# A change to a kernel

A Trainium2 kernel in raw Bass. Each change is traced through the code before it is run; then its result is given, and at the end why.

## The inputs

From the reference program:

~~~python
D_MODEL = 1024
BATCH = 1
SEQ = 512
DEPTH = 1
CHUNK = 64
POOL_WIDTH = 1024
POOL_WINDOWS = (2, 4, 8, 16)
POOL_GROUPS = len(POOL_WINDOWS)
POOL_GROUP_WIDTH = POOL_WIDTH // POOL_GROUPS
HGRN_WIDTH = 1024
HGRN_EXPAND = 128
HGRN_HEADS = HGRN_WIDTH // HGRN_EXPAND
HGRN_HEAD_V = HGRN_WIDTH // HGRN_HEADS
MIX_WIDTH = POOL_WIDTH + HGRN_WIDTH
IN_WIDTH = 2 * POOL_WIDTH + 4 * HGRN_WIDTH
EPS = 1e-6
N_BRANCH = 4
BRANCH_WIDTH = 512
Q_BLOCK = 128
GM_GROUPS = 4
GM_CHUNK = 128
GM_GROUP_DIM = BRANCH_WIDTH // GM_GROUPS
DSA_HEADS = 4
DSA_HEAD_DIM = BRANCH_WIDTH // DSA_HEADS
DSA_LATENT = 128
IDX_HEADS = 4
IDX_DIM = 64
TOPK_MAX = 256
CONV_WIDTH = 3
FOX_HEADS = 4
FOX_HEAD_DIM = BRANCH_WIDTH // FOX_HEADS
W = BRANCH_WIDTH
IN_SPLITS = (
    W, W, W,
    W, DSA_LATENT, IDX_HEADS * IDX_DIM, IDX_DIM, IDX_HEADS, W,
    W, W, W, W,
    W, W, W, FOX_HEADS, W,
    N_BRANCH * D_MODEL,
)
IN_WIDTH_2 = sum(IN_SPLITS)
_drawn_inputs = setup_inputs
def setup_inputs(seed=0):
    out = dict(first_inputs(seed))
    for name, value in second_inputs(seed + 1).items():
        if name != "x":
            out[name + "_2"] = value
    return out
def setup_inputs(seed=0):
    import zlib
    import numpy as np
    out = dict(_drawn_inputs(seed))
    spreads = {}
    factors = {'ada_b': 4.162,
     'pool_scale': 5.148,
     'hgrn_norm_w': 4.024,
     'norm_post_w': 3.37,
     'gm_ln_g_2': 21.889,
     'gm_ln_b_2': 51.127,
     'gm_b_s_2': 10.353,
     'dsa_kv_g_2': 8.0,
     'fox_b_f_2': 29.96}
    for name, (base, spread) in spreads.items():
        noise = np.random.default_rng([zlib.crc32(name.encode()), seed]).standard_normal(out[name].shape)
        drawn = base * np.exp(spread * noise) if base else spread * noise
        out[name] = __import__('jax').numpy.asarray(drawn.astype(out[name].dtype))
    for name, factor in factors.items():
        out[name] = (out[name] * factor).astype(out[name].dtype)
    return out
~~~

## The kernel

This version passes the check below. Parts that the changes do not touch are left out, as marked.

~~~python
import numpy as np
import concourse.bass as bass
from concourse import mybir
from contextlib import ExitStack
P = 128
S = 512
TT = S // P
D = 1024
KT = D // P
HEADS = 8
C = 64
NC = S // C
EPS = 1e-6
U = 1024
RING = 5
# ... lines 16 to 24 left out
ORDER = [u for u in FETCH if u[0] == "fk"]
# ... lines 26 to 32 left out
for kind in ("bs", "bq", "av", "au", "az"):
# ... lines 34 to 36 left out
for kind in ("dq", "dk", "dv", "bz", "dz"):
# ... lines 38 to 40 left out
ORDER += [("w2", j) for j in range(8)]
ADA = ("ada", "gate_ada")
FETCH += ORDER[KT:]
UNIT = {u: n for n, u in enumerate(ORDER)}
USED = [u for u in ORDER if u[0] not in ADA]
STEP = {u: k for k, u in enumerate(USED)}
ADA_RING = 8
# ... lines 48 to 50 left out
WIDTH = {"fk": 7 * P, "pw": 512, "bs": 2 * SIDE}
TOKEN_UNITS = {"i": 4, "wo": 8, "bs": 4, "av": 4, "dv": 4, "w2": 4}
# ... lines 53 to 60 left out
BY_DVE = ("gp", "gh", "pw", "az", "bz", "cz", "dz", "cx", "cb", "br", "w2")
GATE_ORDER = [u for u in USED if u[0] in GATES]
RESULT = {}
FREED = []
_freed = {"act": 0, "dve": 0}
for _kind, _j in USED:
    _per = TOKEN_UNITS.get(_kind, 1)
    if _j % _per:
        continue
    RESULT[_kind, _j // _per] = len(FREED)
    if _kind == "fk" and _j:
        continue
# ... lines 73 to 82 left out
HALVES = [0, 1, 2, 4, 8, 16, 32, 64]
NL = len(HALVES)
_first = STEP["q", 4]
LEVEL_AT = {USED[_first + n]: m for m, n in enumerate([*range(0, 16, 2), 20, 22, 24, 26, 28, 29, 30, 31])}
WIDEN_AT = {USED[STEP[u] + 1]: m for u, m in LEVEL_AT.items()}
assert len(LEVEL_AT) == len(WIDEN_AT) == 2 * NL and STEP["q", 7] < _first + 20 and USED[_first + 33] == ("gh", 0)
B = 32
NS = NL - 2
LEVEL_BANKS = {}
# ... lines 92 to 99 left out
HEAD_AT = {u: n for n, u in enumerate([("gh", j) for j in range(8)] + [("wo", 0), ("wo", 1)])}
# ... lines 101 to 113 left out
TOPK_STEPS = [3, 3, 3, 0, 2, 2, 1, 1, 1, 1, 1, 1] + 15 * [2]
# ... lines 115 to 119 left out
TOGETHER = {("wo", 15): 4, ("bs", 2): 3, ("w2", 7): 2}
# ... lines 121 to 123 left out
def topk_rounds(slot):
    if slot not in range(len(TOPK_STEPS)):
        return []
    first = sum(TOPK_STEPS[:slot])
    return [(1 + i // ROUNDS, i % ROUNDS) for i in range(first, min(first + TOPK_STEPS[slot], 3 * ROUNDS))]
# ... lines 129 to 133 left out
for _name, _n in (("c", 8), ("ada_b", 16), ("pre_w", 8), ("pool_scale", 8), ("lb", 8), ("nw", 1),
                  ("conv_w", 12)):
    PAR[_name] = slice(_at, _at + _n)
    _at += _n
NPAR = _at
def program(nc, dram, out):
    f32, f32r, bf16, i32 = mybir.dt.float32, mybir.dt.float32r, mybir.dt.bfloat16, mybir.dt.int32
    ALU, ACT, AX = mybir.AluOpType, mybir.ActivationFunctionType, mybir.AxisListType
    with ExitStack() as ctx:
# ... lines 143 to 162 left out
        gate_post = at("gate_post", R_GP, [P, D])
# ... lines 164 to 178 left out
        def cols(n):
# ... lines 180 to 182 left out
        ss_h, rstd_h, ss_kv, rstd_kv, ss_o, rstd_o = (cols(n) for n in (4, 4, 4, 4, 8, 8))
        top_max, top_neg, row_sum, row_inv = cols(32), cols(32), cols(32), cols(32)
        bn, bn_mean, rstd_v, cum_q, idx_w, top8, bf_col, pick_f, forget_tok = (
            cols(n) for n in (24, 8, 4, 16, 16, 8, 1, 8, 16))
        x_in = at("x_in", R_V, [P, TT, D])
        ada_raw = [at("ada_raw0", R_K, [P, ADA_RING // 2, U]), at("ada_raw1", R_B, [P, ADA_RING // 2, U])]
        turn_x = at("turn_x", R_H, [P, TT, P])
        squares = at("squares", R_G, [P, D])
# ... lines 191 to 194 left out
        junk = at("junk", R_X, [P, D])
# ... lines 196 to 204 left out
        values = at("values", R_V, [P, TT, D])
# ... lines 206 to 224 left out
        x_again = at("x_again", R_V, [P, TT, D])
        x2_at = at("x2", R_B, [P, TT, D])
        x2 = [x2_at[:, t, :] for t in range(TT)]
        gate_row = at("gate_row", R_HT + 16384, [P, D])
        post_row = at("post_row", R_HT + 20480, [P, D])
        kv_row = at("kv_row", R_H + 8192, [P, P])
        norm_row = at("norm_row", R_H, [P, D])
        x2_normed = at("x2_normed", R_K, [P, TT, D])
        left_squares, y_squares = at("left_squares", R_X, [P, TT, S]), at("y_squares", R_X + 4096, [P, S])
        first_hi, first_lo = at("first_hi", R_G, [P, U], f32r), at("first_lo", R_G + 4096, [P, U], f32r)
        x2_squares = at("x2_squares", R_H + 4096, [P, D])
# ... lines 236 to 274 left out
        final_row = at("final_row", R_K, [P, D])
        assert M + 33024 <= nc.sbuf_usable_end, (M, nc.sbuf_usable_end)
        acc = [ctx.enter_context(nc.psum_tensor(f"acc{n}", [P, S], f32)) for n in range(4)]
        side = [ctx.enter_context(nc.psum_tensor(f"side{n}", [P, S], f32)) for n in range(4)]
        def sem(name):
            return ctx.enter_context(nc.semaphore(name))
# ... lines 281 to 287 left out
        unit_used = sem("unit_used")
        freed = {"act": sem("freed_act"), "dve": sem("freed_dve")}
# ... lines 290 to 313 left out
        left_squared = sem("left_squared")
        tiles_made, f_heads_made = sem("tiles_made"), sem("f_heads_made")
        x2_rstd, x2_norm_made, x2T_made, h2_hi_made, h2_made = (
            sem(n) for n in ("x2_rstd", "x2_norm_made", "x2T_made", "h2_hi_made", "h2_made"))
        small_rows, up_here, spatial_here, masked = sem("small_rows"), sem("up_here"), sem("spatial_here"), sem("masked")
        lat_rstd, lat_made, idxT_made, idxT_copied = sem("lat_rstd"), sem("lat_made"), sem("idxT_made"), sem("idxT_copied")
        dots_made, relu_made, cut_made = sem("dots_made"), sem("relu_made"), sem("cut_made")
        relu_used, sel_made = sem("relu_used"), sem("sel_made")
        latq_made, latq_copied = sem("latq_made"), sem("latq_copied")
        logits_made, max_made, exp_made, probs_made = sem("logits_made"), sem("max_made"), sem("exp_made"), sem("probs_made")
        turned, bank2_read, summed, bank3_read = (
            sem(n) for n in ("turned", "bank2_read", "summed", "bank3_read"))
        bn_made, bn_rstd, v_made, mixed_made, mixed_read = (
            sem(n) for n in ("bn_made", "bn_rstd", "v_made", "mixed_made", "mixed_read"))
        y_final, y_hi_made, y_made = sem("y_final"), sem("y_hi_made"), sem("y_made")
        fgt_made, fgt_abs, fgt_ln, fgt_sum, fgt_hi, fgt_ready = (
# ... lines 330 to 335 stand in the diff
            by, n = FREED[result]
            eng.wait_ge(freed[by], n)
        def wait_read(eng, use):
            copies, n = banks_read(use)
            eng.wait_ge(level_copied if copies == "level" else outer_copied, n)
        def wait_tile(eng, end, t):
            if t < TT - 1:
                eng.wait_ge(tiles_made, (TT - 1) * GROUP_ENDS.index(end) + t + 1)
            else:
                eng.wait_ge(unit_used, STEP[end] + 1)
        def split_at(k):
            if USED[k] == ("bs", 0):
                return first_hi[:, :], first_lo[:, :]
            return w_hi[:, k % SPLITS, :], w_lo[:, k % SPLITS, :]
        def ada_tile(j):
            return ada_raw[j % ADA_RING // 4][:, j % 4, :]
        def gate_e(n):
            return silu_e[:, :] if n < 16 else silu_e2[:, :]
        def level_view(tile, half):
            return tile.rearrange("p (n w) -> p n w", w=2 * half)
        block = ctx.enter_context(nc.Block())
        @block.sync
        def _(sp):
            for kind, j in FETCH:
                if kind == "x":
                    sp.dma_start(x_in[:, j, :], dram["x"][j * P:(j + 1) * P, :]).then_inc(x_here[j], 16)
                    continue
                if kind == "ada":
                    last = j - ADA_RING
                    if last >= 0:
                        sp.wait_ge(ada_summed, ada_count("ada", last))
                        if last == 3:
                            sp.wait_ge(mod_summed, 2)
                    sp.dma_start(ada_tile(j), dram["ada"][j, :, :]).then_inc(ada_in[j % ADA_RING], 16)
                    continue
                n = UNIT[kind, j]
                if n >= RING:
                    last = ORDER[n - RING]
                    if last[0] == "gate_ada":
                        sp.wait_ge(ada_summed, ada_count(*last))
                    else:
                        sp.wait_ge(lo_made, STEP[last] + 1)
                if kind == "gate_ada":
                    src = dram["ada_w"][j * P:(j + 1) * P, 2 * D:3 * D]
                else:
                    src = dram[kind][j if kind != "wo" else j // 8 * 8 + wo_pair(j), :, :]
                width = WIDTH.get(kind, U)
                sp.dma_start(raw[:, n % RING, 0:width], src).then_inc(raw_in[n % RING], 16)
            out_tiles = out.rearrange("(t p) d -> p t d", p=P)
            for t in range(TT):
                sp.wait_ge(left_made, t + 1)
                sp.wait_ge(out_made, t + 1)
                sp.dma_start(out_tiles[:, t, :], x2[t]).then_inc(stored, 16)
            sp.wait_ge(stored, 16 * TT)
        @block.gpsimd
        def _(pool):
# ... lines 392 to 417 left out
            def window_sums(g):
# ... lines 419 to 422 left out
                for r in range(g + 1):
                    dst, shift = sums[r % 2], 1 << r
                    reach += shift
                    ins = nc.gpsimd.tensor_tensor(out=dst[:, :, reach:], in0=src[:, :, reach:],
                                                  in1=src[:, :, reach - shift:16 + S - shift], op=ALU.add)
# ... lines 428 to 439 left out
            pool.wait_ge(unit_used, STEP["gh", 7] + 1)
# ... lines 441 to 447 left out
            for o, name in enumerate(("w_uk", "w_uv")):
# ... lines 449 to 462 left out
            pool.wait_ge(unit_used, STEP["br", 2 * KT - 1] + 1)
            pool.dma_start(final_row[:, :], dram["final_g"].partition_broadcast(P)).then_inc(final_here, 16)
        @block.scalar
        def _(act):
# ... lines 467 to 471 left out
            def split_hi(k):
                kind, j = USED[k]
                n, width = UNIT[kind, j], WIDTH.get(kind, U)
                act.wait_ge(raw_in[n % RING], 16 * (n // RING + 1))
                if k >= SPLITS and (kind, j) != ("bs", 0):
                    act.wait_ge(unit_used, k - SPLITS + 1)
                nc.scalar.activation(split_at(k)[0][:, 0:width], raw[:, n % RING, 0:width], ACT.Copy)\
# ... lines 479 to 486 left out
            def rstd_of_x(t):
                then(nc.scalar.activation(rstd[:, t:t + 1], ss[:, t:t + 1], ACT.Ln, scale=1.0 / D, bias=EPS))
# ... lines 489 to 498 left out
            def copy_xT(kt):
                act.wait_ge(xT_made, kt) if kt < 7 else act.wait_ge(x7_made, 1)
                nc.scalar.activation(hT_full[:, kt, :], (acc + side)[kt][:, :], ACT.Copy).then_inc(xT_copied, 1)
# ... lines 502 to 518 left out
            def copy_out(dst, result, by, **more):
                nc.scalar.activation(dst, acc[result % 4][:, :], ACT.Copy, **more).then_inc(by, 1)
            def enter_second_block():
                def square_y(t):
                    wait_tile(act, ("wo", 15), t)
                    nc.scalar.activation(y_squares[:, :], acc[(RESULT["wo", 1] + t) % 4][:, :], ACT.Square,
                                         accum_out=ss_y[:, 4 + t:5 + t]).then_inc(y_squared, 1)
                def rstd_of_y(t):
                    act.wait_ge(y_squared, t + 1)
                    then(nc.scalar.activation(rstd_y[:, t:t + 1], ss_y[:, 4 + t:5 + t], ACT.Ln, scale=1.0 / D,
                                              bias=ss_y[:, 8 + t:9 + t]))
                    nc.scalar.activation(rstd_y[:, t:t + 1], rstd_y[:, t:t + 1], ACT.Exp, scale=-0.5).then_inc(y_rstd, 1)
                def rstd_of_x2(t):
                    act.wait_ge(x2_made, t + 1)
                    then(nc.scalar.activation(x2_squares[:, :], x2[t], ACT.Square, accum_out=ss_h[:, t:t + 1]))
                    then(nc.scalar.activation(rstd_h[:, t:t + 1], ss_h[:, t:t + 1], ACT.Ln, scale=1.0 / D, bias=EPS))
                    nc.scalar.activation(rstd_h[:, t:t + 1], rstd_h[:, t:t + 1], ACT.Exp, scale=-0.5).then_inc(x2_rstd, 1)
                def upper_h2(t):
                    for n in (2 * t, 2 * t + 1):
                        act.wait_ge(x2T_made, n + 1)
                        half = n % 2
                        nc.scalar.activation(hT_hi[:, 4 * half:4 * half + 4, t * P:(t + 1) * P],
# ... lines 541 to 562 left out
            def side_slot(slot):
# ... lines 564 to 569 left out
                for s in SUM_AT.get(slot, []):
                    if s % 4 == 3:
# ... lines 572 to 577 left out
                        else:
                            tok = slice((q % TT) * P, (q % TT + 1) * P)
                            nc.scalar.activation(y_raw["d"][:, :, tok], side[3][:, :].rearrange("p (h s) -> p h s", s=P),
# ... lines 581 to 623 left out
            def copy_outer(m):
                act.wait_ge(scores_made, m + 1)
                pair, l = m // NL, m % NL
                if l == NS:
                    ps = side[LEVEL_BANKS[m][0] % 4]
                    for b in (0, 2):
                        ins = nc.scalar.activation(blocks(attn[pair], b, b + 1),
                                                   ps[b * B:(b + 1) * B, :].rearrange("p (n s) -> p n s", s=B), ACT.Copy)
# ... lines 632 to 640 left out
            for k, (kind, j) in enumerate(USED):
# ... lines 642 to 653 left out
                if g is not None:
                    act.wait_ge(d_made, g + 1)
                    if g:
                        act.wait_ge(unit_used, STEP["pw", g - 1] + 1)
# ... lines 658 to 672 left out
                if (kind, j) not in EARLIER and (kind, j) not in GROUP_ENDS and k >= KT:
                    act.wait_ge(unit_used, k + 1)
                if (kind, j) == ("fk", KT - 1):
                    for h in range(HEADS - 1):
                        if h < HEADS - 2:
                            act.wait_ge(f_heads_made, h + 1)
                        else:
                            act.wait_ge(unit_used, k + 1)
                        nc.scalar.activation(forget_g[:, h, :], (acc + side)[h][:, :], ACT.Exp, scale=-1.0)\
                            .then_inc(freed["act"] if h < 4 else side_f_read, 1)
                if kind == "f":
                    nc.scalar.activation(forget_g[:, j, :], acc[RESULT[kind, j] % 4][:, :], ACT.Exp, scale=-1.0)\
                        .then_inc(freed["act"], 1)
                if kind == "q":
                    nc.scalar.activation(queries[:, j, :], acc[RESULT[kind, j] % 4][:, :], ACT.Copy)\
                        .then_inc(freed["act"], 1)
                if kind == "u":
                    if j >= 2:
                        act.wait_ge(d_lo_made, j // 2)
                    nc.scalar.activation(u_pad[:, j % 2, 16:], acc[RESULT[kind, j] % 4][:, :], ACT.Copy)\
                        .then_inc(freed["act"], 1)
# ... lines 694 to 701 left out
                if (kind, j % 4) == ("i", 3):
                    act.wait_ge(d_lo_made, 4)
                    for t in range(TT):
                        r = RESULT["i", j // 4] + t
                        wait_tile(act, (kind, j), t)
                        nc.scalar.activation(values[:, t, (j // 4) * S:(j // 4 + 1) * S], acc[r % 4][:, :], ACT.Copy)\
                            .then_inc(freed["act"], 1)
# ... lines 709 to 714 left out
                if (kind, j) == ("wo", 7):
                    for t in range(TT):
                        r = RESULT["wo", 0] + t
                        wait_tile(act, (kind, j), t)
                        nc.scalar.activation(y_left[:, t, :], acc[r % 4][:, :], ACT.Copy).then_inc(freed["act"], 1)
# ... lines 720 to 726 left out
                if (kind, j) == ("bs", 3):
                    for t in range(TT):
                        wait_tile(act, (kind, j), t)
                        nc.scalar.activation(side_tok[:, t, :], acc[(RESULT["bs", 0] + t) % 4][:, 0:SIDE], ACT.Copy)\
                            .then_inc(freed["act"], 1)
# ... lines 732 to 792 left out
                if kind == "ga":
                    if j >= 2:
                        wait_freed(act, RESULT["br", (j - 2) // 2] + j % 2)
                    nc.scalar.activation(sig[:, j % 2, :], acc[r % 4][:, :], ACT.Sigmoid).then_inc(freed["act"], 1)
# ... lines 797 to 801 left out
                if (kind, j) == ("w2", 3):
                    for t in range(TT):
                        wait_freed(act, RESULT["w2", 0] + t)
                        nc.scalar.activation(h_squares[:, t, :], x2[t][:, 0:S], ACT.Square, accum_out=ss_o[:, t:t + 1])\
                            .then_inc(h_sq, 1)
                if (kind, j) == ("w2", 7):
                    act.wait_ge(left_scaled, 1)
                    for t in range(TT):
                        wait_freed(act, RESULT["w2", 1] + t)
# ... lines 811 to 820 left out
        def _(dve):
# ... lines 822 to 826 left out
            def add_ada(kind, j):
# ... lines 828 to 834 left out
                else:
                    nc.vector.scalar_tensor_tensor(out=gate_post[:, :], in0=raw[:, n % RING, :], scalar=silu_c[:, j:j + 1],
                                                   in1=gate_post[:, :], op0=ALU.mult, op1=ALU.add).then_inc(ada_summed, 1)
# ... lines 838 to 878 left out
            def split_lo(k):
                kind, j = USED[k]
                n, width = UNIT[kind, j], WIDTH.get(kind, U)
# ... lines 882 to 888 left out
                hi, lo = split_at(k)
                nc.vector.tensor_tensor(out=lo[:, 0:width], in0=raw[:, n % RING, 0:width],
                                        in1=hi[:, 0:width].bitcast(f32), op=ALU.subtract).then_inc(lo_made, 1)
# ... lines 892 to 908 left out
            def widen_products(m):
# ... lines 910 to 918 left out
                half = HALVES[l]
# ... lines 920 to 925 left out
            def copy_level(m):
                pair, l = m // NL, m % NL
                half, ps, dst = HALVES[l], side[LEVEL_BANKS[m][0] % 4], near[pair]
# ... lines 929 to 941 left out
            def bound_gate(n):
                dve.wait_ge(silu_exp, n + 1)
                nc.vector.tensor_scalar(gate_e(n), gate_e(n), 1.0, 1.0e19, ALU.add, ALU.min).then_inc(silu_bound, 1)
            def finish_gate(n, result, dst):
                dve.wait_ge(silu_sig, n + 1)
                ins = nc.vector.tensor_tensor(out=dst, in0=acc[result % 4][:, :], in1=gate_e(n), op=ALU.mult)
                ins.then_inc(freed["dve"], 1)
# ... lines 949 to 996 left out
            def enter_second_block():
                def make_x2(t):
# ... lines 999 to 1003 left out
                    nc.vector.tensor_tensor(out=x2[t][:, S:D], in0=x2[t][:, S:D], in1=x_again[:, t, S:D], op=ALU.add)\
                        .then_inc(freed["dve"], 1)
                    nc.vector.scalar_tensor_tensor(out=x2[t][:, 0:S], in0=y_left[:, t, :], scalar=rstd_y[:, t:t + 1],
                                                   in1=x_again[:, t, 0:S], op0=ALU.mult, op1=ALU.add).then_inc(x2_made, 1)
# ... lines 1008 to 1013 left out
                def lower_h2(t):
                    for n in (2 * t, 2 * t + 1):
                        dve.wait_ge(h2_hi_made, n + 1)
                        half = n % 2
# ... lines 1018 to 1066 left out
            def make_constants():
# ... lines 1068 to 1075 left out
                for l, half in list(enumerate(HALVES))[1:NS]:
                    then(nc.vector.tensor_scalar(junk[:, 0:B], later[:, :], float(half), None, ALU.is_ge))
                    then(nc.vector.scalar_tensor_tensor(out=level_mask[:, l, :], in0=later[:, :], scalar=float(2 * half),
# ... lines 1079 to 1085 left out
                then(nc.vector.tensor_scalar(one_low, low_b, -1.0, 1.0, ALU.mult, ALU.add))
# ... lines 1087 to 1091 left out
            then(nc.vector.tensor_scalar(tmp8, tmp8, 1.0, None, ALU.add))
# ... lines 1093 to 1096 left out
            nc.vector.tensor_tensor_reduce(out=squares[:, :], in0=x_in[:, 1, :], in1=x_in[:, 1, :], scale=1.0, scalar=0.0,
                                           op0=ALU.mult, op1=ALU.add, accum_out=ss[:, 1:2]).then_inc(x_squared, 1)
# ... lines 1099 to 1103 left out
            nc.vector.tensor_scalar(hT_full[:, 0, :], acc[0][:, :], scale_a[:, 0:1], mod[:, 0:1], ALU.mult, ALU.add)                .then_inc(h_full, 1)
# ... lines 1105 to 1112 left out
            for k, (kind, j) in enumerate(USED):
# ... lines 1114 to 1131 left out
                if before[0] in ("az", "bz", "cz"):
# ... lines 1133 to 1135 left out
                    dve.wait_ge(freed["dve"], FREED[RESULT[before]][1])
# ... lines 1137 to 1164 left out
                for h in GATES_AT.get((kind, j), []):
                    dve.wait_ge(f_sig, h + 1)
                    then(nc.vector.tensor_scalar(forget_g[:, h, :], forget_g[:, h, :], one_low[:, h:h + 1],
                                                 low_b[:, h:h + 1], ALU.mult, ALU.add))
                    nc.vector.tensor_scalar(keys[:, h, :], forget_g[:, h, :], -1.0, 1.0, ALU.mult, ALU.add)\
# ... lines 1170 to 1176 left out
                for h in range(HEADS - 1) if (kind, j) == ("fk", KT - 1) else [7] if kind == "f" else []:
# ... lines 1178 to 1181 left out
                    nc.vector.tensor_scalar(forget_g[:, h, :], forget_g[:, h, :], 1.0, 1.0e19, ALU.add, ALU.min)\
# ... lines 1183 to 1190 left out
                if kind == "pw":
                    dve.wait_ge(unit_used, k + 1)
                    wait_freed(dve, RESULT["gp", 2 * j + 1])
                    for o in range(2):
                        r = RESULT["pw", j] + o
                        nc.vector.scalar_tensor_tensor(out=mix_pool[:, 2 * j + o, :], in0=acc[r % 4][:, :],
                                                       scalar=par[:, PAR["pool_scale"]][:, 2 * j + o:2 * j + o + 1],
                                                       in1=silu_out[:, o, :], op0=ALU.mult, op1=ALU.mult)\
                            .then_inc(freed["dve"], 1)
# ... lines 1200 to 1204 left out
                if (kind, j) == ("wo", 10):
                    dve.wait_ge(gate_summed, 2)
                    dve.wait_ge(rows_here, 32)
                    for o in range(2):
                        half = slice(o * S, (o + 1) * S)
                        then(nc.vector.tensor_tensor(out=gate_row[:, half], in0=side[1 + o][:, :], in1=gate_row[:, half],
                                                     op=ALU.add))
                        then(nc.vector.tensor_tensor(out=gate_post[:, half], in0=gate_row[:, half], in1=post_row[:, half],
                                                     op=ALU.mult))
                    dve.wait_ge(left_squared, TT)
                    nc.vector.tensor_scalar(ss_y[:, 8:12], ss_y[:, 0:4], 1.0 / D, EPS, ALU.mult, ALU.add)\
# ... lines 1216 to 1235 left out
                if kind == "bq" and j:
                    w = (j + 1) * P
                    for h in range(4):
# ... lines 1239 to 1246 left out
                        else:
                            ins = nc.vector.scalar_tensor_tensor(out=sc, in0=relu[:, n % 2, 0:w], scalar=weight, in1=sc,
                                                                 op0=ALU.mult, op1=ALU.add)
# ... lines 1250 to 1260 left out
                if kind == "au" and j < 2:
                    for t in (2 * j, 2 * j + 1):
# ... lines 1263 to 1265 left out
                        nc.vector.scalar_tensor_tensor(out=v_norm[:, t, :], in0=v_norm[:, t, :],
                                                       scalar=rstd_v[:, t:t + 1], in1=ln_rows[:, 1, :],
                                                       op0=ALU.mult, op1=ALU.add).then_inc(v_made, 1)
                if kind == "cx":
                    wait_freed(dve, RESULT["cc", j])
                    dve.wait_ge(unit_used, k + 1)
                    if j == 0:
                        then(nc.vector.memset(conv_in[:, 0:2], 0.0))
                    nc.vector.tensor_tensor(out=conv_in[:, 2:], in0=acc[r % 4][:, :], in1=c_gate[:, :], op=ALU.mult)\
                        .then_inc(freed["dve"], 1)
# ... lines 1276 to 1278 left out
                    for tap in (1, 2):
                        then(nc.vector.scalar_tensor_tensor(out=conv[:, :], in0=conv_in[:, tap:tap + S],
                                                            scalar=taps[:, 4 * tap + j:4 * tap + j + 1], in1=conv[:, :],
                                                            op0=ALU.mult, op1=ALU.add))
                if kind == "cb":
                    dve.wait_ge(unit_used, k + 1)
                    nc.vector.tensor_tensor(out=y_raw["c"][:, j, :], in0=acc[r % 4][:, :], in1=conv[:, :], op=ALU.mult)\
                        .then_inc(freed["dve"], 1)
                if (kind, j) == ("dv", 3):
                    for t in (2, 3):
                        wait_tile(dve, (kind, j), t)
                        nc.vector.tensor_copy(fox_v[:, t, :], acc[(RESULT["dv", 0] + t) % 4][:, :])\
                            .then_inc(freed["dve"], 1)
                slot = k - SLOT0
                side_slot(slot)
                if slot in MIXED_AT:
# ... lines 1295 to 1297 left out
                    nc.vector.tensor_tensor(out=mixed[:, :].rearrange("p (c t) -> p c t", t=P),
                                            in0=side[g % 2][:, :].rearrange("p (c t) -> p c t", t=P),
                                            in1=mix_b[:, g, :].unsqueeze(1).broadcast_to([P, TT, P]), op=ALU.add)\
# ... lines 1301 to 1303 left out
                if slot == FORGET_AT:
                    dve.wait_ge(fgt_made, 1)
                    then(nc.vector.memset(forget_r[:, :].bitcast(f32), 0.0))
                    then(nc.vector.tensor_scalar(forget[:, 0, :], side[0][0:4, :], bf_col[0:4, :], None, ALU.add))
# ... lines 1308 to 1316 left out
                    nc.vector.tensor_tensor_scan(out=forget[:, 0, :], data0=forget[:, 1, :], data1=forget[:, 0, :],
                                                 initial=0.0, op0=ALU.mult, op1=ALU.add).then_inc(fgt_sum, 1)
                    dve.wait_ge(fgt_sum, 1)
                    dve.wait_ge(fgt_hi, 1)
                    then(nc.vector.tensor_tensor(out=forget[:, 1, :], in0=forget[:, 0, :],
                                                 in1=forget_r[0:4, :].bitcast(f32), op=ALU.add))
# ... lines 1323 to 1328 left out
                if kind == "br":
                    dve.wait_ge(unit_used, k + 1)
                    for o in range(2):
                        g = 2 * j + o
                        wait_freed(dve, RESULT["ga", g])
                        first = g % 4 == 0
                        if first and j >= 2:
                            dve.wait_ge(m_made, j // 2)
                        dst = merged[:, :] if first else merged_part[:, :]
                        nc.vector.tensor_tensor(out=dst, in0=acc[(r + o) % 4][:, :], in1=sig[:, g % 2, :], op=ALU.mult)\
                            .then_inc(freed["dve"], 1)
                        wait_freed(dve, r + o)
                        if not first:
                            ins = nc.vector.tensor_tensor(out=merged[:, :], in0=merged[:, :], in1=merged_part[:, :],
                                                          op=ALU.add)
# ... lines 1344 to 1352 left out
                if (kind, j) == ("w2", 3):
                    for t in range(TT):
                        r = RESULT["w2", 0] + t
                        wait_tile(dve, (kind, j), t)
                        nc.vector.tensor_tensor(out=x2[t][:, 0:S], in0=acc[r % 4][:, :], in1=x2[t][:, 0:S],
                                                op=ALU.add).then_inc(freed["dve"], 1)
                if (kind, j) == ("w2", 4):
                    dve.wait_ge(h_sq, 4)
                    dve.wait_ge(final_here, 16)
                    nc.vector.tensor_scalar(rstd_o[:, 4:8], ss_o[:, 0:4], 1.0 / D, EPS, ALU.mult, ALU.add)
                    for t in range(TT):
                        wait_freed(dve, RESULT["w2", 0] + t)
                        ins = nc.vector.tensor_tensor(out=x2[t][:, 0:S], in0=x2[t][:, 0:S], in1=final_row[:, 0:S],
                                                      op=ALU.mult)
                    ins.then_inc(left_scaled, 1)
                if (kind, j) == ("w2", 7):
                    def finish_right(t):
                        dve.wait_ge(h_rstd, t + 1)
                        nc.vector.scalar_tensor_tensor(out=x2[t][:, S:D], in0=x2[t][:, S:D], scalar=rstd_o[:, t:t + 1],
                                                       in1=final_row[:, S:D], op0=ALU.mult, op1=ALU.mult)\
# ... lines 1373 to 1381 stand in the diff
        @block.tensor
        def _(pe):
            def weights(k, first=True):
                if first:
                    pe.wait_ge(lo_made, k + 1)
                return split_at(k)
            def bank(result):
                if result >= 4:
                    wait_freed(pe, result - 4)
                return acc[result % 4]
            def product(ps, w, x, first, last):
                nc.tensor.matmul(ps, w[0], x[0], start=first, stop=False)
                nc.tensor.matmul(ps, w[0], x[1], start=False, stop=False)
                return nc.tensor.matmul(ps, w[1], x[0], start=False, stop=last)
            def panel(k, kind, j, early=None, midway=None):
                hi, lo = weights(k)
                ps = bank(RESULT[kind, j])
                for kt in range(KT):
                    if kt == 2 and early is not None:
                        early()
                    if kt == KT // 2 and midway is not None:
                        midway()
                    cols = slice(kt * P, (kt + 1) * P)
                    ins = product(ps[:, :], (hi[:, cols], lo[:, cols]), (hT_hi[:, kt, :], hT_lo[:, kt, :]),
                                  kt == 0, kt == KT - 1)
                ins.then_inc(unit_used, 1)
            def token_units(k, kind, j, source, width, x_ready=None, tile_done=None, early=None):
                per, count = TOKEN_UNITS[kind], TOGETHER.get((kind, j), 1)
                for t in range(TT):
                    r = RESULT[kind, j // per] + t
# ... lines 1412 to 1417 stand in the diff
                        ps = bank(r) if first else acc[r % 4]
                        for a in range(2):
                            x = source(2 * ((j - i) % per) + a)
                            cols = slice(a * width, (a + 1) * width)
                            if early is not None and (t, a) == (1, 0):
                                early()
                            ins = product(ps[:, 0:width], (x[0][:, tok], x[1][:, tok]), (hi[:, cols], lo[:, cols]),
                                          first and a == 0, last and a == 1)
                        if t == TT - 1:
                            ins.then_inc(unit_used, 1)
                    if (kind, j) in GROUP_ENDS and t < TT - 1:
                        ins.then_inc(tiles_made, 1)
                    if tile_done is not None:
                        tile_done(t)
            def level_scores(m):
                pair, l = m // NL, m % NL
                half = HALVES[l]
                if l == 0:
                    wait_freed(pe, RESULT["q", 4 * pair + 3])
                    pe.wait_ge(f_made, 4 * pair + 4)
                else:
                    pe.wait_ge(level_x, m)
                for use in LEVEL_BANKS[m]:
                    if use >= 4:
                        wait_read(pe, use - 4)
                if m == 0:
                    pe.wait_ge(side_f_read, 3)
                for h in range(4):
                    k, q = keys[:, 4 * pair + h, :], queries[:, 4 * pair + h, :]
                    if half == C:
                        ps = side[LEVEL_BANKS[m][h // 2] % 4]
                        for t in range(TT):
                            n0 = (h % 2 * TT + t) * C
                            ins = nc.tensor.matmul(ps[0:C, n0:n0 + C], k[:, t * P:t * P + C], q[:, t * P + C:(t + 1) * P],
                                                   start=True, stop=True)
                        continue
                    ps = side[LEVEL_BANKS[m][0] % 4]
                    for b in range(S // B):
                        tok = slice(b * B, (b + 1) * B)
                        if half == B:
                            if b % 2:
                                continue
                            width, right = B, q[:, (b + 1) * B:(b + 2) * B]
                        elif half:
                            width, right = B // 2, level_view(q[:, tok], half)[:, :, half:]
                        else:
                            width, right = B, q[:, tok]
                        p0, n0 = b % 4 * B, (h * TT + b // 4) * width
                        ins = nc.tensor.matmul(ps[p0:p0 + B, n0:n0 + width], k[:, tok], right, start=True, stop=True)
# ... lines 1467 to 1485 left out
            def head_output(n):
# ... lines 1487 to 1489 left out
                for t in range(TT):
                    cols = slice(t * P, (t + 1) * P)
                    nc.tensor.matmul(side[3][:, cols], values[:, t, n * P:(n + 1) * P], attn[n // 4][:, n % 4, cols],
                                     start=(t == 0), stop=False)
                pe.wait_ge(states_made, n + 1)
                for c in range(1, TT):
                    cols = slice(c * P, (c + 1) * P)
                    ins = nc.tensor.matmul(side[3][:, cols], states[:, c - 1, :], queries[:, n, cols],
# ... lines 1498 to 1540 left out
            def logits(s):
                q, h = s // 4 % TT, s % 4
                w = (q + 1) * P
                ps = side[s % 2]
                tok = slice(q * P, (q + 1) * P)
                if s >= 2:
                    pe.wait_ge(exp_made, s - 1)
                if s < SPARSE:
# ... lines 1549 to 1552 left out
                    nc.tensor.matmul(ps[:, 0:w], lat_q[:, h, tok], latT[:, 0:w], start=True, stop=False)
                    bias = sel_of[q] if q else causal16[:, :]
                    ins = nc.tensor.matmul(ps[:, 0:w], ident16[:, :], bias, start=False, stop=True)
                else:
# ... lines 1557 to 1560 left out
                    nc.tensor.matmul(ps[:, 0:w], fox_q[:, h, tok], fox_k[:, h, 0:w], start=True, stop=False)
                    nc.tensor.matmul(ps[:, 0:w], pick[:, h:h + 1].broadcast_to([36, P]), forget_r[:, 0:w],
                                     start=False, stop=False)
                    ins = nc.tensor.matmul(ps[:, w - P:w], ident16[:, :], causal16[:, :], start=False, stop=True)
# ... lines 1565 to 1600 left out
            def turn_tile(t, kt):
                return nc.tensor.matmul((acc + side)[kt][:, t * P:(t + 1) * P], x_in[:, t, kt * P:(kt + 1) * P],
                                        turn_x[:, t, :], start=True, stop=True)
            def sum_mod(kt):
# ... lines 1605 to 1610 left out
                for o in range(2):
                    ps = side[3][:, 8 * o + kt:8 * o + kt + 1]
                    for strip in direct:
                        at_ = (strip % 4) * 256 + o * P
                        nc.tensor.matmul(ps, ada_tile(j)[:, at_:at_ + P], silu_c[:, strip:strip + 1],
                                         start=(strip == direct[0]), stop=False)
                    pe.wait_ge(ada_summed, ada_count("ada", j))
                    for a in range(2):
                        ins = nc.tensor.matmul(ps, ada_acc[:, kt % 2, a, o * P:(o + 1) * P], ones[:, 0:1],
                                               start=(a == 0 and not direct), stop=(a == 1))
                ins.then_inc(mod_summed, 1)
            for _ in range(EARLY_WORK):
                nc.tensor.matmul(acc[0][:, 0:P], ident[:, :], ident[:, :], start=True, stop=True)
# ... lines 1624 to 1635 left out
            for k, (kind, j) in enumerate(USED):
                if (kind, j) in EARLIER:
                    continue
                head = HEAD_AT.get((kind, j))
                if kind == "fk":
                    hi, lo = weights(k)
                    pe.wait_ge(h_lo, j + 1)
                    for h in range(HEADS - 1):
                        cols = slice(h * P, (h + 1) * P)
# ... lines 1645 to 1647 left out
                        ins = product((acc + side)[h][:, :], (hi[:, cols], lo[:, cols]), (hT_hi[:, j, :], hT_lo[:, j, :]),
# ... lines 1649 to 1656 left out
                    ins.then_inc(unit_used, 1)
# ... lines 1658 to 1663 left out
                if kind == "br":
                    hi, lo = weights(k)
                    for o in range(2):
                        name = "abcd"[2 * (j % 2) + o]
                        pe.wait_ge(y_made, 1 + FINAL.index((name, 3)))
                        ps = bank(RESULT[kind, j] + o)
                        for kt in range(4):
                            cols = slice((4 * o + kt) * P, (4 * o + kt + 1) * P)
                            ins = product(ps[:, :], (hi[:, cols], lo[:, cols]),
                                          (y_hi[name][:, kt, :], y_lo[name][:, kt, :]), kt == 0, kt == 3)
                    ins.then_inc(unit_used, 1)
                if kind == "w2":
                    pe.wait_ge(m_made, 2 * (j % 4) + 2)
                    token_units(k, kind, j, lambda kt: (m_hi[:, kt, :], m_lo[:, kt, :]), S)
                if kind == "pw":
                    pe.wait_ge(d_lo_made, j + 1)
                    hi, lo = weights(k)
                    for o in range(2):
                        ps = bank(RESULT[kind, j] + o)
                        for a in range(2):
                            cols = slice(a * 256 + o * P, a * 256 + (o + 1) * P)
                            ins = product(ps[:, :], (hi[:, cols], lo[:, cols]), (d_hi[:, a, :], d_lo[:, a, :]),
                                          a == 0, a == 1)
                    ins.then_inc(unit_used, 1)
# ... lines 1688 to 1710 left out
                if (kind, j) == ("bq", 0):
                    pe.wait_ge(lat_made, TT)
                    for t in range(TT):
                        for n, src in enumerate((lat[:, t, :], side_tok[:, t, P:2 * P], side_tok[:, t, 2 * P:3 * P],
# ... lines 1715 to 1792 left out
    arrays["w2"] = strips(a["w_out_2"][0], 512)
# ... lines 1794 to 1811 left out
~~~

## The check

Each version is built for the chip and then run in the instruction-level simulator with its race detector on. The run must end, and the outputs must be finite and agree with the reference within bounds. A version can fail by a data race, a semaphore race, a deadlock, NaN or inf, wrong values, a read of memory that it has not written, or a refusal by the build. The simulator fills memory that was never written with NaN and refuses most reads of bytes that still belong to an earlier tile.

## Change 1, to the kernel above

~~~diff
--- before.py
+++ after.py
@@ -330,6 +330,7 @@
             sem(n) for n in ("fgt_made", "fgt_abs", "fgt_ln", "fgt_sum", "fgt_hi", "fgt_ready"))
         cum_made, cum_read, pick_made = sem("cum_made"), sem("cum_read"), sem("pick_made")
         m_sum, m_hi_made, m_made = sem("m_sum"), sem("m_hi_made"), sem("m_made")
+        half_made = sem("half_made")
         h_sq, h_rstd, left_scaled, left_made, out_made, final_here = (
             sem(n) for n in ("h_sq", "h_rstd", "left_scaled", "left_made", "out_made", "final_here"))
         def wait_freed(eng, result):
@@ -1373,9 +1374,19 @@
                             .then_inc(out_made, 1)
                     for t in range(TT):
                         r = RESULT["w2", 1] + t
-                        wait_tile(dve, (kind, j), t)
-                        nc.vector.tensor_tensor(out=x2[t][:, S:D], in0=acc[r % 4][:, :], in1=x2[t][:, S:D],
-                                                op=ALU.add).then_inc(freed["dve"], 1)
+                        if t < TT - 1:
+                            wait_tile(dve, (kind, j), t)
+                            nc.vector.tensor_tensor(out=x2[t][:, S:D], in0=acc[r % 4][:, :], in1=x2[t][:, S:D],
+                                                    op=ALU.add).then_inc(freed["dve"], 1)
+                        else:
+                            dve.wait_ge(half_made, 1)
+                            nc.vector.tensor_tensor(out=x2[t][:, S:S + 256], in0=acc[r % 4][:, 0:256],
+                                                    in1=x2[t][:, S:S + 256], op=ALU.add)
+                            finish_right(t - 1)
+                            wait_tile(dve, (kind, j), t)
+                            nc.vector.tensor_tensor(out=x2[t][:, S + 256:D], in0=side[0][:, 0:256],
+                                                    in1=x2[t][:, S + 256:D], op=ALU.add).then_inc(freed["dve"], 1)
+                            continue
                         if t:
                             finish_right(t - 1)
                     finish_right(TT - 1)
@@ -1412,6 +1423,23 @@
                     tok = slice(t * P, (t + 1) * P)
                     if x_ready is not None:
                         x_ready(t)
+                    if kind == "w2" and j >= per and t == TT - 1:
+                        if j == per:
+                            bank(r)
+                        for half, ps in enumerate((acc[r % 4], side[0])):
+                            for i in range(count - 1, -1, -1):
+                                first, last = (j - i) % per == 0, (j - i) % per == per - 1
+                                hi, lo = weights(k - i, False)
+                                for a in range(2):
+                                    x = source(2 * ((j - i) % per) + a)
+                                    cols = slice(a * width + half * 256, a * width + (half + 1) * 256)
+                                    ins = product(ps[:, 0:256], (x[0][:, tok], x[1][:, tok]), (hi[:, cols], lo[:, cols]),
+                                                  first and a == 0, last and a == 1)
+                                if half == 1:
+                                    ins.then_inc(unit_used, 1)
+                            if half == 0 and last:
+                                ins.then_inc(half_made, 1)
+                        continue
                     for i in range(count - 1, -1, -1):
                         hi, lo = weights(k - i, t == 0)
                         first, last = (j - i) % per == 0, (j - i) % per == per - 1
~~~

### Trace

1. Hunks in order.
 - Hunk 1 adds the semaphore `half_made`.
 - Hunk 2 (DVE, `("w2", 7)`): tiles 0 to 2 are unchanged. Tile 3 waits `half_made >= 1`, adds `acc[r % 4][:, 0:256]` into `x2[3][:, S:S + 256]`, runs `finish_right(2)`, waits for the tile, adds `side[0][:, 0:256]` into `x2[3][:, S + 256:D]` with the `freed["dve"]` increment, and continues.
 - Hunk 3 (PE, `token_units`): for `w2`, j >= 4, t = 3, the 512-column product splits into 256 columns in `acc[r % 4]` and 256 in `side[0]`. `unit_used` is raised in half 1 and `half_made` at the end of half 0.

2. Which trips take the branch? `TOKEN_UNITS["w2"]` is 4 and `TOGETHER[("w2", 7)]` is 2, so the later group runs as j = 4 (count 1), j = 5 (count 1) and j = 7 (count 2, units 6 and 7). The main loop skips `EARLIER` units. The definition of `EARLIER` is left out, but the count of 2 at j = 7 only makes sense with unit 6 in it. For i in (1, 0) at j = 7, `(j - i) % per` is 2, then 3.

3. Columns. `width` is S = 512. The old slice was a*512 to (a+1)*512. The new ones are a = 0: 0:256 and 256:512; a = 1: 512:768 and 768:1024. Together they cover the 1024 columns of the unit once. `source` gets kt = 0,1 (j = 4), 2,3 (j = 5), 4,5 and 6,7 (j = 7), the same eight strips as before. `acc` columns 0:256 go to x2 columns 512:768 and `side[0]` to 768:1024, so the halves match the output.

4. Accumulation flags. At j = 4, `first` is true, so the a = 0 product starts with `start=True` in the acc bank and again in `side[0]`. All later products there use `start=False`, and the last at j = 7, i = 0, a = 1 has `stop=True`. Could another start clear the bits of either bank between j = 4 and j = 7? Tiles 0 to 2 use the three other acc banks, and no printed PE instruction in the `w2` branch touches `side[0]`. The Trainium skill's PSUM page says a start clears bits across the output's own 2 KiB bank. The groups are in separate banks, so nothing is lost.

5. Entry to the acc bank. The old code called `bank(r)` on the first product; the new code calls it once at `j == per`, before both halves. It waits for result r-4, which is tile 3 of `RESULT["w2", 0]`, freed by DVE at `("w2", 3)`. No wait was lost.

6. Entry to `side[0]` has no wait of its own. Could an old reader still be active? Printed users are the gate sum at `("wo", 10)` (banks 1, 2), the forget gate, `mixed` from `side[g % 2]`, and `logits(s)` in `side[s % 2]`. Before any `br` product, PE executes `pe.wait_ge(y_made, 1 + FINAL.index((name, 3)))`, over all four names across j = 0 and 1. Final y of branch d needs the fox logits exponentiated and turned, and final y of branch a needs `mixed`, whose DVE reads of `side[0]` come earlier. The chain inside `side_slot` is partly left out, but the data dependence runs from those reads to `y_made`. On PE, `w2` follows `br` and also waits on `m_made`. The reads are ordered before the new write.

7. Weight waits. `weights(k - i, False)` skips `lo_made`. At t = 0 of the same call, `weights(k - i, t == 0)` already waited for every i. Could unit 6's slot be released early? `unit_used` rises only at half 1, after half 0 has read that unit, and the skill's TensorE page says matmuls complete in program order. The increments come as i = 1, then i = 0: one per unit, as before. At j = 4 and 5 there is one increment each.

8. `half_made`. After the i loop `last` holds the value of i = 0: j = 4 gives 0 == 3, false; j = 5 false; j = 7 gives 3 == 3, true. There is exactly one increment, attached to the final half-0 matmul. `wait_ge(half_made, 1)` has one possible increment to meet. That instruction gets no `unit_used` increment, since `half` is 0.

9. `tiles_made`. The `continue` at t = 3 skips a line conditioned on `t < TT - 1` and `tile_done`, which the `w2` call leaves as None. `wait_tile` for t = 3 waits `unit_used >= STEP[end] + 1`, met by the i = 0 increment of half 1.

10. Bank collision. While PE fills `side[0]`, DVE reads `acc[r % 4]`, which is another tensor and bank. PE has left that bank for good. DVE reads `side[0]` only after the full `unit_used`. `acc[:, 256:512]` of this bank is never read in this group, so leftover bytes do not matter.

11. Deadlock through the moved `finish_right(2)`? It waits `h_rstd >= 3` before DVE frees tile 3. ACT's loop is `wait_freed(act, RESULT["w2", 1] + t)` per t, and its body after that line is left out. Old order: add0, add1, finish0, add2, finish1, add3, finish2, finish3. So ACT already gave `h_rstd` 1 without tile 2's free. A body that computes rstd(t) in its own trip gives value 3 after freed(2). A body lagging one trip would have suited the old order and would hang here. The printed header shows no lag, and the lead `wait_freed` followed by square and rstd within one trip is the plain form, but the deciding lines are unseen. This stays the main residual risk.

12. Same-engine hazards on DVE. The first half add has no increment. ACT squares `x2[3][:, S:D]` after the second add's `freed["dve"]`. Is the first add covered? DVE is a strict FIFO, and the checked kernel has the same form in `ins.then_inc(left_scaled, 1)`, after four adjacent multiplies with only the last signalled. `finish_right(3)` waits `h_rstd >= 4`, which follows ACT's read, so both adds are done. `finish_right(2)` touches x2[2] and the adds touch x2[3]: disjoint.

13. Counts. `freed["dve"]` still rises once per tile, 4 in all, in result order. `finish_right` runs for 0, 1 (old place), 2 (new place) and 3 (after the loop), each once, so the `out_made` order that the store loop expects holds.

14. Legality. Each add has one PSUM fp32 input and one SBUF input, starting at partition 0. Matmul outputs are 256 fp32 columns, 1 KiB, inside one bank. One semaphore is added. No SBUF grows.

15. Weighing. Every traced wait and count closes. The riskiest new access is the unguarded write to `side[0]`, closed by the `y_made` waits before `br`. The riskiest ordering is `finish_right(2)` ahead of tile 3's free, which a per-trip ACT body satisfies. Forecast: the version should pass, with a hang as the chief alternative.

Verdict before the run: it passes the check (chance of passing: 85 in 100).

### Result

The version passed the check. It also gave the right result on a Trainium2 chip.

## Why change 1 passed

A near version failed with a data race:

~~~text
PsumBankConflict: PSUM bank conflict (core 0): DVE READ(acc0) and the earlier PE WRITE(acc0) both use PSUM bank 0, partitions 0-31, and nothing orders them: the earlier instruction is PE instruction #5696 and engine DVE is only synchronized with PE instructions through #5684.
Prior Instruction I-11110 :  PE Matmult out=[dt.float32@acc0_set+256:[[512, 128], [1, 256]]] in=[dt.float32r@w_hi_60_set+768:[[4096, 128], [1, 256]], dt.float32r@m_lo_160_set+3968:[[4096, 128], [1, 128]]] start_tensor_calc=False stop_tensor_calc=True tile_size=(128, 128) tile_position=(0, 0)  update:S[unit_used]++1
[cut]
~~~

From that version to this one (the hunks that bear on the fault; 2 others are left out):

~~~diff
--- before.py
+++ after.py
@@ -1385,5 +1385,5 @@
                             finish_right(t - 1)
                             wait_tile(dve, (kind, j), t)
-                            nc.vector.tensor_tensor(out=x2[t][:, S + 256:D], in0=acc[r % 4][:, 256:S],
+                            nc.vector.tensor_tensor(out=x2[t][:, S + 256:D], in0=side[0][:, 0:256],
                                                     in1=x2[t][:, S + 256:D], op=ALU.add).then_inc(freed["dve"], 1)
                             continue
@@ -1424,17 +1424,19 @@
                     if x_ready is not None:
                         x_ready(t)
-                    if (kind, j) == ("w2", 7) and t == TT - 1:
-                        for half in range(2):
-                            out_cols = slice(half * (S // 2), (half + 1) * (S // 2))
+                    if kind == "w2" and j >= per and t == TT - 1:
+                        if j == per:
+                            bank(r)
+                        for half, ps in enumerate((acc[r % 4], side[0])):
                             for i in range(count - 1, -1, -1):
+                                first, last = (j - i) % per == 0, (j - i) % per == per - 1
                                 hi, lo = weights(k - i, False)
                                 for a in range(2):
                                     x = source(2 * ((j - i) % per) + a)
-                                    cols = slice(a * width + out_cols.start, a * width + out_cols.stop)
-                                    ins = product(acc[r % 4][:, out_cols], (x[0][:, tok], x[1][:, tok]),
-                                                  (hi[:, cols], lo[:, cols]), False, i == 0 and a == 1, True)
+                                    cols = slice(a * width + half * 256, a * width + (half + 1) * 256)
+                                    ins = product(ps[:, 0:256], (x[0][:, tok], x[1][:, tok]), (hi[:, cols], lo[:, cols]),
+                                                  first and a == 0, last and a == 1)
                                 if half == 1:
                                     ins.then_inc(unit_used, 1)
-                            if half == 0:
+                            if half == 0 and last:
                                 ins.then_inc(half_made, 1)
                         continue
~~~

The change lets DVE read the first 256 columns of tile 3 while PE still computes the other 256. The likeliest break is a bank shared by those two accesses. `for half, ps in enumerate((acc[r % 4], side[0]))` puts half 1 in another bank, and DVE takes it with `in0=side[0][:, 0:256]` after `wait_tile`.

The near version wrote both halves to `acc[r % 4][:, out_cols]`. Its message names a DVE read of acc0 and PE #5696, whose output starts at acc0 column 256 and which raises `unit_used`. DVE was synchronised through #5684. One half at j = 7 is 2 units × 2 strips × 3 matmuls = 12, and 5696 − 5684 = 12. So #5684 is likely the matmul that raises `half_made`, and the read likely `acc[r % 4][:, 0:256]`.

The deciding rule is in the message and on the Trainium skill's PSUM page: two engines on one bank and quadrant collide even at disjoint columns. That page reports a hardware error and wrong reads. The near version on a chip: not run. The new bank is also sound as an accumulator: each half starts at j = 4 in its own bank and stops at j = 7. Old users of `side[0]` appear finished through the `y_made` waits before `br`, though part of that chain is unprinted.

The trace in hindsight. The forecast was right. Step 10 decided it, with steps 4 and 8 closing the flags and the single `half_made` increment. Step 6 is false in "Printed users are the gate sum" and the three others it lists: `fk` products in `(acc + side)[h]`, `turn_tile`, and level scores in `side[LEVEL_BANKS[m][0] % 4]` are printed side-bank users too. Those belong to earlier phases, so the order it found stands.

Steps 6, 11 and 12 rested on left-out lines: the inside of `side_slot`, ACT's `h_rstd` body and its read of x2. Step 2 inferred that unit 6 is in `EARLIER`. Step 12 also leaned on the passing `left_scaled` form. The result settles step 11's doubt: `finish_right(2)` ahead of tile 3's free does not hang.

To carry over. When a PSUM result is split so that one engine reads the first part while PE computes the rest, check that the parts lie in different banks or different quadrants, since disjoint columns of one bank and quadrant still conflict. Then check that the borrowed bank has its own start, and that its earlier readers are finished.
